# A change to a kernel

A Trainium2 kernel in Tile. Each change is traced through the code before it is run; then its result is given, and at the end why.

## The inputs

From the reference program:

~~~python
D_MODEL = 1024
BATCH = 1
SEQ = 1024
DEPTH = 1
GLA_HEADS = 4
GLA_DK = D_MODEL // 2 // GLA_HEADS
GLA_DV = D_MODEL // GLA_HEADS
GLA_RANK = 16
GLA_GATE_NORM = 16.0
GDN_HEADS = 8
GDN_DK = D_MODEL // GDN_HEADS
GDN_DV = D_MODEL // GDN_HEADS
CONV_K = 4
CHUNK = 64
D_FF = 4 * D_MODEL
EPS = 1e-6
GLA_QK = GLA_HEADS * GLA_DK
GLA_V = GLA_HEADS * GLA_DV
GDN_QK = GDN_HEADS * GDN_DK
GDN_V = GDN_HEADS * GDN_DV
GDN_CONV_DIM = 2 * GDN_QK + GDN_V
IN_WIDTHS = (GLA_QK, GLA_QK, GLA_V, GLA_V, GLA_RANK,
             GDN_CONV_DIM, GDN_V, GDN_HEADS, GDN_HEADS,
             D_MODEL, D_MODEL)
IN_DIM = 2 * GLA_QK + 2 * GLA_V + GLA_RANK + GDN_CONV_DIM + GDN_V + 2 * GDN_HEADS + 2 * D_MODEL
kernel_name = 'hybrid_gla_gdn_gated_merge_block'
_drawn_inputs = setup_inputs
def setup_inputs(seed: int = 0) -> dict:
    key = jax.random.key(seed)
    ks = jax.random.split(key, 24)
    L, D = DEPTH, D_MODEL
    f32 = jnp.float32
    def nrm(k, shape, scale):
        return jax.random.normal(k, shape, f32) * scale
    def gain(k, n):
        return 1.0 + 0.02 * jax.random.normal(k, (L, n), f32)
    dt = jnp.exp(jax.random.uniform(ks[13], (L, GDN_HEADS), f32, np.log(1e-3), np.log(1e-1)))
    return {
        'x': jax.random.normal(ks[0], (BATCH, SEQ, D), f32),
        'c': jax.random.normal(ks[1], (BATCH, D), f32),
        'ada_w': nrm(ks[2], (L, D, 6 * D), D ** -0.5),
        'ada_b': nrm(ks[3], (L, 6 * D), 0.02),
        'pre_mix_w': gain(ks[4], D),
        'post_mix_w': gain(ks[5], D),
        'pre_mlp_w': gain(ks[6], D),
        'post_mlp_w': gain(ks[7], D),
        'w_in': nrm(ks[8], (L, D, IN_DIM), D ** -0.5),
        'gla_w_lr': nrm(ks[9], (L, GLA_RANK, GLA_QK), GLA_RANK ** -0.5),
        'gla_b_lr': nrm(ks[10], (L, GLA_QK), 0.1),
        'gla_onorm_w': gain(ks[11], GLA_DV),
        'gdn_conv_w': nrm(ks[12], (L, CONV_K, GDN_CONV_DIM), CONV_K ** -0.5),
        'gdn_a_log': jnp.log(jax.random.uniform(ks[14], (L, GDN_HEADS), f32, 1.0, 16.0)),
        'gdn_dt_bias': dt + jnp.log(-jnp.expm1(-dt)),
        'gdn_onorm_w': gain(ks[15], GDN_DV),
        'w_branch_gla': nrm(ks[16], (L, GLA_V, D), GLA_V ** -0.5),
        'w_branch_gdn': nrm(ks[17], (L, GDN_V, D), GDN_V ** -0.5),
        'w_out': nrm(ks[18], (L, D, D), D ** -0.5),
        'mlp_w1': nrm(ks[19], (L, D, D_FF), D ** -0.5),
        'mlp_w2': nrm(ks[20], (L, D_FF, D), D_FF ** -0.5),
    }
def setup_inputs(seed=0):
    import zlib
    import numpy as np
    out = dict(_drawn_inputs(seed))
    spreads = {}
    factors = {'pre_mix_w': 3.241,
     'post_mix_w': 4.996,
     'pre_mlp_w': 19.06,
     'post_mlp_w': 24.034,
     'gla_onorm_w': 31.208,
     'gdn_onorm_w': 32.409,
     'gla_b_lr': 3.012}
    for name, (base, spread) in spreads.items():
        noise = np.random.default_rng([zlib.crc32(name.encode()), seed]).standard_normal(out[name].shape)
        drawn = base * np.exp(spread * noise) if base else spread * noise
        out[name] = __import__('jax').numpy.asarray(drawn.astype(out[name].dtype))
    for name, factor in factors.items():
        out[name] = (out[name] * factor).astype(out[name].dtype)
    return out
~~~

## The kernel

This version passes the check below. Parts that the changes do not touch are left out, as marked.

~~~python
from contextlib import ExitStack, nullcontext
import concourse.bass as bass
import concourse.tile as tile
from concourse import mybir
from concourse.masks import make_identity
from concourse._compat import with_exitstack
F32 = mybir.dt.float32
F32R = mybir.dt.float32r
I32 = mybir.dt.int32
U32 = mybir.dt.uint32
AF = mybir.ActivationFunctionType
ALU = mybir.AluOpType
# ... lines 13 to 21 left out
class InOrder:
# ... lines 23 to 34 left out
    def behind(self):
        return self.tc.issue_after(self.recent)
@with_exitstack
def block_kernel(ctx: ExitStack, tc: tile.TileContext, x, c, ada_w, ada_b, pre_mix_w, post_mix_w,
# ... lines 39 to 44 left out
    cp = ctx.enter_context(tc.tile_pool(name="cp", bufs=1))
    sm = ctx.enter_context(tc.tile_pool(name="sm", bufs=3))
    w4 = ctx.enter_context(tc.tile_pool(name="w4", bufs=1))
    rp = ctx.enter_context(tc.tile_pool(name="rp", bufs=2))
# ... lines 49 to 51 left out
    V, A, G, T = engines = [InOrder(tc, e) for e in (nc.vector, nc.scalar, nc.gpsimd, nc.tensor)]
# ... lines 53 to 58 left out
    def t4(shape=(128, 1024), dt=F32, p="t", tag="w4"):
        return w4.tile(list(shape), dt, tag=tag, name=nm(p), bufs=tag_bufs[tag])
    def pmt():
        return pm.tile([128, 1024], F32, tag="pm", name=nm("pm"))
    def pat(shape=(128, 512)):
        return pa.tile(list(shape), F32, tag="pa", name=nm("pa"))
    def dump(name, src, dst=None):
        if dbg and name in dbg:
            DMA.dma_start(dbg[name] if dst is None else dst(dbg[name]), src)
    def rsqrt(v, n):
        if n == 64:
            r, t = t4((128, n), p="rs"), t4((128, n), p="rt")
        else:
            r, t = small(n, "rs"), small(n, "rt")
# ... lines 73 to 82 left out
    def small(n, p="s", bufs=3, dt=F32):
        return sm.tile([128, n], dt, tag=f"{p}{n}", name=nm(p), bufs=bufs)
# ... lines 85 to 89 left out
    def silu_twice(ps):
        t = t4(p="si")
        A.activation(t, ps, AF.Tanh, scale=0.5)
        for h_ in (slice(0, 512), slice(512, 1024)):
            last["ev"] = V.scalar_tensor_tensor(t[:, h_], t[:, h_], 1.0, ps[:, h_], ALU.add, ALU.mult).ins
        return t
    def sigmoid(dst, src, eng):
        A.activation(dst, src, AF.Tanh, scale=0.5)
        if eng is A:
            A.activation(dst, dst, AF.Copy, scale=0.5, bias=0.5)
        else:
            eng.tensor_scalar(dst, dst, 0.5, 0.5, ALU.mult, ALU.add)
# ... lines 102 to 109 left out
    for src, n in ((c, 8), (ada_b, 48), (pre_mix_w, 8), (pre_mlp_w, 8), (post_mix_w, 8), (post_mlp_w, 8), (gla_b_lr, 4),
                   (gla_onorm_w, 2), (gdn_onorm_w, 1)):
# ... lines 112 to 120 left out
    for dst, src in smalls:
        G.dma_start(dst, src)
# ... lines 123 to 128 left out
    ones = onesR.bitcast(F32)
# ... lines 130 to 138 left out
    quad = cp.tile([128, 4, 32], F32, name="quad")
    for a in range(0, 128, 32):
        V.tensor_copy(quad[a:a + 32], ident[a:a + 32, a:a + 32].unsqueeze(1).to_broadcast([32, 4, 32]))
    vcol = cp.tile([128, 95], F32, name="vcol")
# ... lines 143 to 146 left out
    am2 = cp.tile([128, 8], F32, name="am2")
    bm1 = cp.tile([128, 8], F32, name="bm1")
    def load_w(w, c0, n=256):
        raw = rp.tile([128, 8, n], F32, tag="raw", name=nm("raw"))
# ... lines 151 to 173 left out
        A.activation(xT[i], xs[i], AF.Square, accum_out=ssq[:, i:i + 1])
    def x_root(i0, n):
        v = small(n, "xv")
        V.tensor_scalar(v, ssq[:, i0:i0 + n], 1.0 / D, EPS, ALU.mult, ALU.add)
        return rsqrt(v, n)
    def x_scale(i0, n, r):
        for i in range(n):
            V.tensor_scalar(xs[i0 + i], xs[i0 + i], r[:, i:i + 1], None, ALU.mult)
    def x_tr(i, ds):
        for d in ds:
            T.transpose(banks[d][:, i % 4 * 128:(i % 4 + 1) * 128], xs[i][:, d * 128:(d + 1) * 128], ident)
    def x_copy(E, g, d):
        h_ = slice(g * 512, (g + 1) * 512)
        (A.copy if E is A else V.tensor_copy)(xT[d][:, h_], banks[d])
    accs, pac, pcol = {}, {}, {}
    def ada_pe(p):
        pac[p] = pat()
        for k in range(8):
            j = k % 4 * 32
            T.matmul(pac[p][j:j + 32, :], sc32[:, k, :], araw[(p, k // 2)][:, k % 2].rearrange("p a b -> p (a b)"),
                     start=(k < 4), stop=(k >= 4))
    def ada_out(p):
        accs[p] = t4((128, 512), p="acc")
        V.transpose(accs[p], pac[p])
    def ada_fin(p, n=0):
        pcol[p] = pat()
        warm(pcol[p][:, 384:512], n)
        rows = accs[p].rearrange("p (t c q) -> p c t q", c=4, q=32)
        for c_ in range(4):
            T.matmul(pcol[p][32 * c_:32 * c_ + 32, 0:4], quad[:, 0, :], rows[:, c_, :, 0], start=True, stop=True)
    def ada_cols(p):
        d = slice(2 * p, 2 * p + 2)
        V.tensor_tensor(am1[:, d], pcol[p][:, 2:4], premix[:, d], ALU.mult)
        V.tensor_tensor(am1[:, d], am1[:, d], bm1[:, d], ALU.add)
        V.tensor_tensor(sh1[:, d], pcol[p][:, 0:2], adab[:, d], ALU.add)
    hH, hL, hs = [None] * 8, [None] * 8, [None] * 8
    def high(p):
        for d in (2 * p, 2 * p + 1):
            hH[d] = t4(dt=F32R, p="hH")
            for c_ in (slice(0, 512), slice(512, 1024)) if d == 0 else (slice(0, 1024),):
                A.activation(hH[d][:, c_], xT[d][:, c_], AF.Identity, scale=am1[:, d:d + 1], bias=sh1[:, d:d + 1])
    def low(p):
        for d in (2 * p, 2 * p + 1):
            hs[d], hL[d] = t4(p="h"), t4(dt=F32R, p="hL")
            V.tensor_scalar(hs[d], xT[d], am1[:, d:d + 1], sh1[:, d:d + 1], ALU.mult, ALU.add)
            V.tensor_tensor(hL[d], hs[d], hH[d].bitcast(F32), ALU.subtract)
            dump("hT", hs[d], lambda t, d=d: t[d * 128:(d + 1) * 128, :])
    def rhs_full(H, L):
        def get(k, hf, lo):
            t = L[k] if lo else H[k]
            return t[:, hf * 512:(hf + 1) * 512]
        return get
    h_rhs = rhs_full(hH, hL)
    def warm(ap, n):
        for _ in range(n):
            T.transpose(ap, ident, ident)
    cols, ps, ps2 = pat(), pmt(), pmt()
    banks = [ps[:, 0:512], ps[:, 512:1024], ps2[:, 0:512], ps2[:, 512:1024], pat(), pat(), pat(), None]
    for i in (0, 1):
        x_sq(i)
    x_scale(0, 2, x_root(0, 2))
    for i in (0, 1):
        x_tr(i, range(7))
    warm(cols[:, 384:512], 12)
    T.transpose(cols[:, :95], vt, ident[:95, :95])
    T.transpose(cols[:, 128:224], cvt, ident[:96, :96])
    warm(cols[:, 384:512], 4)
    for i in (2, 3):
        x_sq(i)
    x_scale(2, 2, x_root(2, 2))
    V.tensor_copy(vcol, cols[:, :95])
    V.tensor_scalar(ccol, cols[:, 128:224], 0.5, None, ALU.mult)
    V.tensor_scalar(vcol[:, 92:95], vcol[:, 92:95], 0.5, None, ALU.mult)
    ccl, adab, premix, premlp = vcol[:, 0:8], vcol[:, 8:56], vcol[:, 56:64], vcol[:, 64:72]
    blr, gon, don = vcol[:, 88:92], vcol[:, 92:94], vcol[:, 94:95]
    V.scalar_tensor_tensor(bm1, adab[:, 8:16], 1.0, premix, ALU.add, ALU.mult)
    for i in (2, 3):
        x_tr(i, range(7))
    banks[7] = pat()
    warm(banks[7][:, 384:512], 16)
    for i in range(4):
        x_tr(i, (7,))
# ... lines 256 to 282 stand in the diff
    for d, E in ((2, V), (3, V), (4, A), (5, A)):
        x_copy(E, 1, d)
    late_loads()
    clock = [0]
    agenda = []
    def at(dt, fn):
        agenda.append((clock[0] + dt, len(agenda) + uid[0] * 100000, fn))
        agenda.sort(key=lambda e: e[:2])
        uid[0] += 1
    def run_due():
        while agenda and agenda[0][0] <= clock[0]:
            fn = agenda.pop(0)[2]
            with tc.issue_after(last["pe"]):
                fn()
    def tick():
        clock[0] += 1
        run_due()
    def flush():
        while agenda:
            tick()
    def conv_w_tile(raw_ap, shape, tag="wt", E=G, src=None):
        wH = t4(shape, F32R, "wH", tag)
        wL = t4(shape, F32R, "wL", tag)
        A.copy(wH, raw_ap)
        if src is None:
            E.tensor_tensor(wL, raw_ap, wH.bitcast(F32), ALU.subtract)
        else:
            A.activation(wL, raw_ap, AF.Copy, scale=-1.0)
            G.dma_start(wL, src, accum_op=ALU.add)
        return wH, wL
    def load_raw(w, c0, n=256):
        return raws0.pop(c0, None) or load_w(w, c0, n)
    def mm3(ps_ap, wh, wl, xh, xl, first, end):
        T.matmul(ps_ap, wh, xh, start=first, stop=False)
        T.matmul(ps_ap, wh, xl, start=False, stop=False)
        last["pe"] = T.matmul(ps_ap, wl, xh, start=False, stop=end).ins
    def dense_k(ps, wH, wL, rhs, k):
        for (wt, lo) in ((wH, 0), (wH, 1), (wL, 0)):
            for hf in range(2):
                last["pe"] = T.matmul(ps[:, hf * 512:(hf + 1) * 512], wt[:, k, :], rhs(k, hf, lo),
                                      start=(k == 0 and wt is wH and lo == 0), stop=(k == 7 and wt is wL)).ins
    plan = [(w_in, C_DK + j * 256, 256, 8, (1, 4)) for j in range(1, 4)]
    plan += [(w_in, c0 + j * 256, 256, 8, V) for c0 in (C_MA, C_MD) for j in range(4)]
    for hh in range(4):
        plan += [(w_in, C_AQ + hh * 128, 128, 8, V), (w_in, C_AK + hh * 128, 128, 8, V),
                 (w_in, C_AV + hh * 256, 256, 4, V), (w_in, C_AG + hh * 256, 256, 8, V)]
    plan += [(w_in, c0 + h * 128, 128, 8, E) for h in range(8) for c0, E in ((C_DQ, (1, 5) if h else (4, 6)), (C_DV, (1, 3)), (C_DG, (1, 4)))]
    plan += [(w, j * 256, 256, 8, None) for w in (w_bgla, w_bgdn) for j in range(4)]
    def conv_w_later(raw_ap, shape, dh, dl, src=None):
        w = [None, None]
        def high():
            w[0] = t4(shape, F32R, "wH", "wt")
            A.copy(w[0], raw_ap)
        def low():
            w[1] = t4(shape, F32R, "wL", "wt")
            if src is None:
                V.tensor_tensor(w[1], raw_ap, w[0].bitcast(F32), ALU.subtract)
            else:
                A.activation(w[1], raw_ap, AF.Copy, scale=-1.0)
                G.dma_start(w[1], src, accum_op=ALU.add)
        at(dh, high)
        at(dl, low)
        return w
    def splits():
        early = {}
        def load(e):
            early[e] = load_raw(*plan[e][:3])
        first = next(e for e, p_ in enumerate(plan) if p_[1] == C_DQ)
        for e, (w, c0, n, kt, E) in enumerate(plan):
            raw = early.pop(e) if e > first else load_raw(w, c0, n)
            if e < 3:
                for i in range(2):
                    part = raw[:, :, i * 128:(i + 1) * 128]
                    yield conv_w_later(part, (128, 8, 128), *E) if e or i else conv_w_tile(part, (128, 8, 128), E=V)
            elif type(E) is tuple:
                at(E[1] + 1, lambda: load(e + 1))
                yield conv_w_later(raw, (128, 8, 128), *E)
            elif kt == 4:
                yield [conv_w_tile(raw[:, 4 * i:4 * i + 4, :], (128, 4, 256), E=E) for i in range(2)]
            else:
                for i in range(n // 128):
                    c1 = c0 + i * 128
                    src = w[:, c1:c1 + 128].rearrange("(k p) c -> p k c", p=128)
                    if i == n // 128 - 1 and e > first and e + 1 < len(plan):
                        at(4, lambda: load(e + 1))
                    part = raw[:, :, i * 128:(i + 1) * 128]
                    if E:
# ... lines 370 to 377 stand in the diff
        cur = ahead[1] or next(ahead[0])
        ahead[1] = next(ahead[0])
        return cur
    def dense_b(rhs):
        wH, wL = next_w()
        ps = pmt()
        for k in range(8):
            dense_k(ps, wH, wL, rhs, k)
            tick()
        return ps
    def dense_n(n, rhs):
        for _ in range(n):
            yield dense_b(rhs)
    def first_tiles():
        pk, pl = [pmt(), pmt()], []
        warm(pk[0][:, 0:128], 8)
        def mm(w, d, wlo, hlo, start, stop):
            for hf in range(2):
                hs_ = slice(hf * 512, (hf + 1) * 512)
                if w == 2:
                    last["pe"] = T.matmul(pl[hf][:64, :], wS[:, d, :], h_rhs(d, hf, hlo), start=start, stop=stop).ins
                else:
                    last["pe"] = T.matmul(pk[w][:, hs_], wk[w][wlo][:, d, :], h_rhs(d, hf, hlo), start=start, stop=stop).ins
        def a_(p, ws=(0, 2, 1)):
            for d in (2 * p, 2 * p + 1):
                for w in ws:
                    mm(w, d, 0, 0, d == 0, False)
        def b_(p, w):
            for d in (2 * p, 2 * p + 1):
                mm(w, d, 1, 0, False, False)
        def c_(p, w):
            for d in (2 * p, 2 * p + 1):
# ... lines 410 to 417 stand in the diff
            x_tr(i, (6, 7))
        for d in (6, 7):
            x_copy(A, 1, d)
        wS = t4((128, 8, 64), F32R, "wS", "wt")
        A.copy(wS[:, :, 0:32], raw_lba)
        c_(0, 0)
        fill = {1: ((b_, 0, 1), (c_, 0, 1), (a_, 0, (2,)), (c_, 0, 2)), 2: ((b_, 1, 0), (c_, 1, 0), (c_, 1, 2)),
                3: ((b_, 2, 0), (b_, 1, 1), (c_, 2, 0))}
        for p in range(1, 4):
            f = [lambda e=e: e[0](*e[1:]) for e in fill[p]]
            ada_pe(p)
            ada_out(p)
            f[0]()
            ada_fin(p)
            ada_cols(p)
            if p == 1:
                V.tensor_tensor(wS[:, :, 32:64], raw_lba, wS[:, :, 0:32].bitcast(F32), ALU.subtract)
                pl[:] = [pat(), pat()]
            high(p)
            for fn in f[1:]:
                fn()
            low(p)
            if p == 2:
                ahead[1] = next(ahead[0])
            a_(p)
        b_(3, 0)
        c_(3, 0)
        y0 = key_copy(0, pk[0])
        c_(2, 2)
        c_(3, 2)
        sb, sb2 = t4((64, 1024), p="lba"), t4((64, 1024), p="lb2")
        for hf in range(2):
            A.copy(sb2[:, hf * 512:(hf + 1) * 512], pl[hf][0:64, :])
        c_(1, 1)
        for p in (2, 3):
            b_(p, 1)
        for p in (2, 3):
            c_(p, 1)
        for s_ in (1, 2, 3):
            key_tap(0, pk[0], y0, s_)
        t0 = key_tanh(y0)
        y1 = key_copy(1, pk[1])
        V.tensor_copy(sb[0:32], sb2[32:64])
        V.tensor_add(sb[0:32], sb[0:32], sb2[0:32])
        key_silu(y0, t0)
        for s_ in (1, 2, 3):
            key_tap(1, pk[1], y1, s_)
        return sb, y0, y1
    lrS = t4((96, 1024), F32R, p="lrS")
    wlrS = t4((96, 512), F32R, p="wlrS")
    ba_d = dr.tile([2, 8, 1024], F32, name="ba_d")
    gc_d = dr.tile([8, 1024], F32, name="gc_d")
    be_d = dr.tile([8, 1024], F32, name="be_d")
    ner_d = dr.tile([8, 1024], F32, name="ner_d")
    dec_d = dr.tile([64], F32, name="dec_d")
    betaC = cp.tile([128, 64], F32, name="betaC")
    rbC = cp.tile([128, 64], F32, name="rbC")
    nbrC = cp.tile([128, 64], F32, name="nbrC")
    gcN = cp.tile([128, 64], F32, name="gcN")
    ksC = cp.tile([128, 64], F32, name="ksC")
    beC = cp.tile([128, 64], F32, name="beC")
    nbrX = cp.tile([128, 32], F32, name="nbrX")
    decB = cp.tile([128, 64], F32, name="decB")
    def gates_small(sb):
        G.dma_start(ba_d[0], sb[16:24, :])
        G.dma_start(ba_d[1], sb[24:32, :])
        tmp64 = t4((64, 8, 128), p="s64")
        bt, at_, beta, e, u, l, w, gc = [tmp64[:, i, :] for i in range(8)]
        G.dma_start(bt, ba_d[0].rearrange("h (t q) -> (h t) q", q=128))
        G.dma_start(at_, ba_d[1].rearrange("h (t q) -> (h t) q", q=128))
# ... lines 488 to 506 left out
        def g8():
# ... lines 508 to 510 left out
            V.tensor_tensor_scan(gc, ones[:64, :], l, 0.0, ALU.mult, ALU.add)
# ... lines 512 to 523 left out
        def g12():
            z["ps"] = pat()
            for i, src in enumerate((beta, gc, kse)):
                T.transpose(z["ps"][:, i * 64:(i + 1) * 64], src, ident[:64, :64])
        def g13():
            A.activation(gcN, z["ps"][:, 64:128], AF.Copy, scale=-1.0)
            A.activation(beC, z["ps"][:, 64:128], AF.Exp)
            for i, dst in ((0, betaC), (2, ksC)):
                V.tensor_copy(dst, z["ps"][:, i * 64:(i + 1) * 64])
# ... lines 533 to 557 left out
        A.activation(y, ps, AF.Copy, scale=ccol[:, 3 * 24 + 8 + h:3 * 24 + 8 + h + 1])
# ... lines 559 to 568 left out
    def r3(t, n=8):
        return t.rearrange("p (t q) -> p t q", t=n)
# ... lines 571 to 574 left out
    def blocks(dst, src, rows=range(0, 128, 32)):
        for a in rows:
            for b in range(0, 128, 32):
                V.transpose(dst[b:b + 32, :, a:a + 32], src[a:a + 32, :, b:b + 32])
    def token_sums(sq, dst, dt, add=0.0):
        z = {}
        def part(hf):
            if not hf:
                z["t"], z["r"] = t4(p="sqt"), small(32, "sqr", 2)
            h_ = slice(hf * 512, (hf + 1) * 512)
            V.transpose(z["t"][:, h_], sq[:, h_])
            V.reduce_sum(z["r"][:, hf * 16:(hf + 1) * 16], r3(z["t"][:, h_], 16), axis=mybir.AxisListType.X)
        def total():
            ps = pat()
            T.matmul(ps[:, 0:32], quad.rearrange("p a b -> p (a b)"), z["r"], start=True, stop=True)
            for c in range(4):
                V.tensor_scalar(dst[32 * c:32 * c + 32], ps[32 * c:32 * c + 32, 0:32].rearrange("p (t c) -> p c t", c=4)[:, c],
                                add, None, ALU.add)
        at(dt, lambda: part(0))
        at(dt + 1, lambda: part(1))
        at(dt + 6, total)
# ... lines 596 to 599 left out
    def mask_decay(h):
        G.affine_select(out=r3(Dk[h]), in_=r3(Dk[h]), compare_op=ALU.is_ge, fill=-1e30, base=0,
                        pattern=[[0, 8], [1, 128]], channel_multiplier=-1)
    def key_head(h, k, on, tr, sq, ex, gram, times_):
        z = {}
        def transposes(hf):
            z[hf] = pt = pat()
            for i in range(4):
                T.transpose(pt[:, i * 128:(i + 1) * 128], k[:, (hf * 4 + i) * 128:(hf * 4 + i + 1) * 128], ident)
        def squares(hf):
            if not hf:
                z["tok"] = t4(p="ktok")
            pt = z.pop(hf)
# ... lines 613 to 617 left out
        def decays(hf):
            gr = Dk[h]
            for t in range(hf * 4, hf * 4 + 4):
                A.activation(gr[:, t * 128:(t + 1) * 128], gr[:, t * 128:(t + 1) * 128], AF.Exp,
                             bias=gcN[:, h * 8 + t:h * 8 + t + 1])
        def grams(hf):
            z["g", hf] = pt = pat()
# ... lines 625 to 627 left out
        def times(hf):
            if not hf:
                z["a0"] = t4(p="a0")
            h_ = slice(hf * 512, (hf + 1) * 512)
            V.tensor_mul(z["a0"][:, h_], z.pop(("g", hf)), Dk[h][:, h_])
        def spill():
            Dk.pop(h)
            a3 = r3(z["a0"])
# ... lines 636 to 640 left out
        for hf in range(2):
# ... lines 642 to 652 left out
    def key_norms():
# ... lines 654 to 661 left out
        ps = pat()
# ... lines 663 to 668 left out
    def solve():
        RB = 16
        X = [t4((128, RB, 64), p="X") for _ in range(4)]
        nb = small(64, "nb", bufs=1)
        with tc.issue_after(last["dma"]):
            DMA.dma_start(nb, be_d.rearrange("h (u q) -> (h u) q", q=64))
        for b in range(4):
            with tc.issue_after(last["dma"]):
                DMA.dma_start(X[b], X_d[:, b * RB:(b + 1) * RB, :])
        yield
        for b in range(4):
            V.tensor_mul(X[b], X[b], nb.unsqueeze(1).to_broadcast([128, RB, 64]))
            G.affine_select(out=X[b], in_=X[b], compare_op=ALU.is_gt, fill=0.0, base=-b * RB,
                            pattern=[[-1, RB], [1, 64]], channel_multiplier=0)
        yield
        tmp = t4((128, 1024), p="Xt")
        for j in range(1, 63):
            n = 63 - j
            row = X[j // RB][:, j % RB, j + 1:]
            ops, off = [], 0
            for b in sorted(range(4), key=lambda b: (b != (j + 1) // RB, b)):
# ... lines 690 to 694 left out
                V.tensor_mul(tv, row.unsqueeze(1).to_broadcast([128, m, n]),
                             X[b][:, 0:m, j:j + 1].to_broadcast([128, m, n]))
                ops.append((X[b][:, 0:m, j + 1:], tv))
            for xv, tv in ops:
                V.tensor_add(xv, xv, tv)
            yield
        for b in range(4):
            G.affine_select(out=X[b], in_=X[b], compare_op=ALU.not_equal, fill=1.0, base=-b * RB,
                            pattern=[[-1, RB], [1, 64]], channel_multiplier=0)
            at(3, lambda b=b: ST.dma_start(U_d[:, b * RB:(b + 1) * RB, :], X[b]))
        yield
# ... lines 706 to 708 left out
    def gdn_head(h):
# ... lines 710 to 716 left out
        a21 = sm.tile([64, 8, 64], F32, tag="a21", name=nm("a21"), bufs=1)
# ... lines 718 to 724 left out
        def u1():
            lo, hi = slice(0, 32), slice(32, 64)
            for a_ in (lo, hi):
                for b_ in (lo, hi):
                    V.transpose(t11[b_, :, a_], U[a_, :, b_])
        halves = (slice(64, 128), slice(0, 64))
        def u2():
            py = pat()
            for t in range(NT):
                T.matmul(py[halves[t % 2], t // 2 * 64:t // 2 * 64 + 64], a21[:, t, :], t11[:, t, :], start=True, stop=True)
            on(11, lambda: V.tensor_tensor(yn, r3(py[:, 0:256], 4), colb(nbrX[:, h * 4:h * 4 + 4], 4, 64), ALU.mult))
        def u3():
            pu = [pat(), pat()]
# ... lines 738 to 741 left out
            for e in range(2):
                A.copy(U.rearrange("p (t e) q -> p e t q", e=2)[0:64, e, :, 64:128], r3(pu[e][halves[1 - e], 0:256], 4))
        def conv_silu(ps, ct, t, late=0):
# ... lines 745 to 763 left out
        vq = small(8, "vq")
        z = {}
        def att(hf):
            if not hf:
                z["att"] = t4(p="attT")
            pt = pat()
            for i in range(4):
                sl = slice((hf * 4 + i) * 128, (hf * 4 + i + 1) * 128)
# ... lines 772 to 776 left out
        def token_part(hf):
            if not hf:
                z["t"], z["r"] = t4(p="sqt"), small(32, "sqr", 2)
            h_ = slice(hf * 512, (hf + 1) * 512)
            V.transpose(z["t"][:, h_], z["qj"][:, h_])
            V.reduce_sum(z["r"][:, hf * 16:(hf + 1) * 16], r3(z["t"][:, h_], 16), axis=mybir.AxisListType.X)
        def token_total():
            ps = pat()
            T.matmul(ps[:, 0:32], quad.rearrange("p a b -> p (a b)"), z["r"], start=True, stop=True)
            def columns():
                for i in range(4):
                    V.tensor_scalar(vq[32 * i:32 * i + 32],
                                    ps[32 * i:32 * i + 32, 0:32].rearrange("p (t c) -> p c t", c=4)[:, i], EPS, None, ALU.add)
            on(33, columns)
# ... lines 791 to 812 left out
        so = small(8, "so")
        c = {"st": None}
        def c0(t):
            sl = slice(t * 128, (t + 1) * 128)
            pv = c["pv"] = pat()
# ... lines 818 to 829 left out
        def c2(t):
            sl = slice(t * 128, (t + 1) * 128)
# ... lines 832 to 840 left out
            if i == 0:
                c["po"] = pat()
# ... lines 843 to 860 left out
        def scale():
            V.tensor_tensor(r3(c["ob"]), r3(c["ob"]), colb(c["rf"], 8), ALU.mult)
        def fin(hf):
            pt, h_ = pat(), slice(hf * 512, (hf + 1) * 512)
# ... lines 865 to 867 left out
            on(53 + late + hf, lambda: V.scalar_tensor_tensor(sg[:, h_], pt, don, sg[:, h_], ALU.mult, ALU.mult))
# ... lines 869 to 881 left out
        def gate(hf):
            h_ = slice(hf * 512, (hf + 1) * 512)
            V.scalar_tensor_tensor(sg[:, h_], sg[:, h_], 1.0, psg[:, h_], ALU.add, ALU.mult)
# ... lines 885 to 891 left out
    def gla_gate(hh):
        b, m = t4(p="b"), t4(p="zm")
        def lr(hf):
            pz, hs_ = pat(), slice(hf * 512, (hf + 1) * 512)
            T.matmul(pz, wlrS[:, hh * 128:(hh + 1) * 128], lrS[:, hs_], start=True, stop=True)
            A.activation(b[:, hs_], pz, AF.Abs, bias=blr[:, hh:hh + 1])
            V.tensor_scalar(m[:, hs_], pz, blr[:, hh:hh + 1], 0.0, ALU.add, ALU.min)
        def decays():
            A.activation(b, b, AF.Exp, scale=-1.0)
            A.activation(b, b, AF.Ln, bias=1.0)
# ... lines 902 to 905 left out
            dec = small(16, "gdec")
# ... lines 907 to 911 left out
    def gla_head(hh):
        E1, E2, dec = gates.pop(hh)
# ... lines 914 to 923 left out
        d12 = small(8, "d12")
# ... lines 925 to 928 left out
        def scores(hf):
            pt = pat()
            for i in range(4):
                t = hf * 4 + i
                c0, c1 = slice(t * 128, t * 128 + 64), slice(t * 128 + 64, t * 128 + 128)
# ... lines 934 to 936 left out
            p3 = r3(pt, 4)
# ... lines 938 to 940 left out
            a_ = slice(hf * 4, hf * 4 + 4)
            A.copy(atH[:, a_], at_[:, a_])
            V.tensor_tensor(atL[:, a_], at_[:, a_], atH[:, a_].bitcast(F32), ALU.subtract)
# ... lines 944 to 950 left out
        def ktr(hf):
            pt = pat()
# ... lines 953 to 955 left out
            k_ = slice(hf * 512, (hf + 1) * 512)
# ... lines 957 to 964 left out
        for g in range(2):
            ps = pmt()
            vtile, vlow = t4((128, 4, 256), F32R, p="v"), t4((128, 4, 256), F32R, p="v", tag="hd")
            for i in range(4):
                tok = slice((g * 4 + i) * 128, (g * 4 + i + 1) * 128)
# ... lines 970 to 977 left out
            A.copy(vtile, r3(ps, 4))
            V.tensor_tensor(vlow, r3(ps, 4), vtile.bitcast(F32), ALU.subtract)
            vts.append((vtile, vlow))
        ob = [t4((128, 4, 256), p="go") for _ in range(2)]
        so = small(8, "gso")
        sts = t4((128, 2, 2, 256), F32R, p="sts")
        c = {"st": None}
        def state(t):
            st, sl = c["st"], slice(t * 128, (t + 1) * 128)
            vh, vl = [v_[:, t % 4, :] for v_ in vts[t // 4]]
            pS = pat()
# ... lines 989 to 996 left out
        def step(t):
            sl = slice(t * 128, (t + 1) * 128)
            vh, vl = [v_[:, t % 4, :] for v_ in vts[t // 4]]
            e = t % 2
            if e == 0:
                c["po"] = pat()
# ... lines 1003 to 1006 left out
                mm3(po[:, e * 256:(e + 1) * 256], qH[:, sl], qL[:, sl], sp[:, 0], sp[:, 1], False, True)
            if t < NT - 2:
                state(t + 1)
            if e:
                for t_ in (t - 1, t):
                    A.activation(ob[t // 4][:, t_ % 4, :], po[:, (t_ % 2) * 256:(t_ % 2 + 1) * 256], AF.Square,
                                 accum_out=so[:, t_:t_ + 1])
                A.copy(ob[t // 4][:, t % 4 - 1:t % 4 + 1, :], po.rearrange("p (t q) -> p t q", t=2))
            if t == NT - 1:
                V.tensor_scalar(so, so, 1.0 / 256, EPS, ALU.mult, ALU.add)
                r = rsqrt(so, 8)
                for g in range(2):
                    G.tensor_tensor(ob[g], ob[g], colb(r[:, g * 4:g * 4 + 4], 4, 256), ALU.mult)
        at(2, lambda: state(0))
        for t in range(NT):
            at(3 + t, lambda t=t: step(t))
        sg = []
        for psg in dense_n(2, h_rhs):
            sg.append(silu_twice(psg))
            if len(sg) == 1 and hh < 3:
                gla_gate(hh + 1)
        def fin(ft, g, half):
            if not half:
                c["pt"] = t4((128, 512), p="obT")
            pt = c["pt"]
            blocks(r3(pt, 4), ob[g][:, :, ft * 128:(ft + 1) * 128], ((0, 32), (64, 96))[half])
            if not half:
                return
            s_ = sg[ft][:, g * 512:(g + 1) * 512]
            V.scalar_tensor_tensor(s_, pt, gon[:, ft:ft + 1], s_, ALU.mult, ALU.mult)
            if g:
                at(2, lambda: ST.dma_start(oa_d[hh * 2 + ft], sg[ft]))
                dump("oaT", sg[ft], lambda t: t[(hh * 2 + ft) * 128:(hh * 2 + ft + 1) * 128, :])
        def fin_pe(ft, g):
            pt, s_ = pat(), sg[ft][:, g * 512:(g + 1) * 512]
            for i in range(4):
                T.transpose(pt[:, i * 128:(i + 1) * 128], ob[g][:, i, ft * 128:(ft + 1) * 128], ident)
            at(1, lambda: V.scalar_tensor_tensor(s_, pt, gon[:, ft:ft + 1], s_, ALU.mult, ALU.mult))
            if g:
                at(3, lambda: A.dma_start(oa_d[hh * 2 + ft], sg[ft]))
                dump("oaT", sg[ft], lambda t: t[(hh * 2 + ft) * 128:(hh * 2 + ft + 1) * 128, :])
        if hh < 3:
            for i, dt in enumerate((1, 3, 10, 12, 18, 20, 25, 27)):
                at(dt, lambda i=i: fin(i // 4, i // 2 % 2, i % 2))
        else:
            for i in range(4):
                at(3 + i, lambda i=i: fin_pe(i % 2, i // 2))
    sig_d = [[dr.tile([128, 1024], F32, name=f"sg_d{i}_{j}") for j in range(8)] for i in range(2)]
    def branch_gate(i):
        for j, ps in enumerate(dense_n(8, h_rhs)):
            s_ = t4(p="sig")
            sigmoid(s_, ps, A)
            at(4, lambda s_=s_, j=j: ST.dma_start(sig_d[i][j], s_))
            yield
    gw_d = [dr.tile([1024], F32, name=f"gw_d{i}") for i in range(2)]
    ADA = ((2048, 16, 72, None), (3072, 24, None, sh2), (4096, 32, None, am2), (5120, 40, 80, None))
    adat = {}
    def ada_rest(n):
        i, k = divmod(n, 8)
        raw = t4(p="araw", tag="sl")
        with tc.issue_after(last["dma"]):
            DMA.dma_start(raw, ada_w[k * 128:(k + 1) * 128, ADA[i][0]:ADA[i][0] + 1024])
        at(8, lambda: ada_sum(i, k, raw))
    def ada_sum(i, k, raw):
        with V.behind():
            if k == 0:
                adat[i] = t4(p="aacc", tag="hd")
                V.tensor_scalar(adat[i], raw, sc[:, k:k + 1], None, ALU.mult)
            else:
                V.scalar_tensor_tensor(adat[i], raw, sc[:, k:k + 1], adat[i], ALU.mult, ALU.add)
        if k == 7:
# ... lines 1078 to 1095 stand in the diff
        V.tensor_copy(row[0:8], ps[0:8, 0:128])
        ST.dma_start(gw_d[i // 3].rearrange("(r p) -> r p", p=128), row[0:8])
    cmask = cp.tile([128, 128], U32, name="cmask")
    def masks():
        causal = t4((128, 128), p="causal")
        G.memset(causal, 1.0)
        G.affine_select(out=causal, in_=causal, compare_op=ALU.is_ge, fill=0.0, base=0,
                        pattern=[[1, 128]], channel_multiplier=-1)
        G.tensor_copy(cmask, causal)
    sb_lba, *keys = first_tiles()
    masks()
    raws0[C_DK + 512] = load_w(w_in, C_DK + 512)
    gates_small(sb_lba)
    begin = clock[0]
    def on(t, fn):
        at(begin + t - clock[0], fn)
    on(6, lambda: raws0.__setitem__(C_DK + 768, load_w(w_in, C_DK + 768)))
    on(22, lambda: raws0.__setitem__(C_MA, load_w(w_in, C_MA)))
    z1 = {}
    on(2, lambda: z1.__setitem__("t", key_tanh(keys[1])))
    on(3, lambda: key_silu(keys[1], z1["t"]))
    key_head(0, keys[0], on, (2, 4), (3, 5), (19, 21), (21, 22), (22, 23))
    key_head(1, keys[1], on, (6, 10), (7, 11), (23, 23), (23, 23), (24, 24))
    for h, ps in enumerate(dense_n(6, h_rhs), 2):
        e_ = clock[0] - begin
        y, z_ = key_copy(h, ps), {}
        for s_ in (1, 2, 3):
            on(e_ + s_, lambda h=h, ps=ps, y=y, s_=s_: key_tap(h, ps, y, s_))
        on(e_ + 4, lambda y=y, z_=z_: z_.__setitem__("t", key_tanh(y)))
        on(e_ + 5, lambda y=y, z_=z_: key_silu(y, z_["t"]))
        ends = {2: ((27, 29), (29, 30), (30, 31)), 3: ((31, 31), (31, 31), (32, 32))}.get(
            h, ((e_ + 11, e_ + 13), (e_ + 13, e_ + 14), (e_ + 14, e_ + 15)))
        key_head(h, y, on, (e_ + 9, e_ + 13), (e_ + 10, e_ + 14), *ends)
    sv = solve()
    at(17, key_norms)
    at(29, lambda: next(sv))
    due = 37.0
    for j in range(64):
        at(int(due), lambda: next(sv, None))
        due += (0.3 + j * (63 - j) * 2.2e-3) * 0.9
    smask[0] = t4(p="smask")
    G.memset(smask[0], 1.0)
    G.memset(smask[0].rearrange("p (t q) -> p t q", q=64)[:, :, 0:1], 0.0)
    for i in range(2):
        for j, _ in enumerate(branch_gate(i)):
            if (i, j) == (0, 1):
                for e in strict:
                    e.strict = False
            if (i, j) == (1, 6):
                gla_gate(0)
    gatt.append(t4((128, 8, 128), p="gatt"))
    G.memset(gatt[0], 0.0)
    for n in range(32):
        at(2 + 13 * n - (n == 28), lambda n=n: ada_rest(n))
    for hh in range(4):
        gla_head(hh)
    class Split:
        def __init__(self, srcs, tags):
            self.srcs, self.tags, self.F, self.H, self.L = srcs, tags, {}, [], []
        def load(self, k):
            f = self.F[k] = t4(p="os", tag=self.tags[k % len(self.tags)])
            DMA.dma_start(f, self.srcs[k])
        def high(self, k):
            self.H.append(t4(dt=F32R, p="oH"))
            A.copy(self.H[k], self.F[k])
        def low(self, k):
            self.L.append(t4(dt=F32R, p="oL"))
            V.tensor_tensor(self.L[k], self.F.pop(k), self.H[k].bitcast(F32), ALU.subtract)
        def split(self, k):
            self.high(k)
            self.low(k)
# ... lines 1167 to 1191 left out
    for j, ps in enumerate(dense_n(8, rhs_full(oa_s.H, oa_s.L))):
# ... lines 1193 to 1203 left out
    for j, ps in enumerate(dense_n(8, od_s.rhs())):
# ... lines 1205 to 1208 left out
        for kp, hf in {1: ((0, 0), (0, 1)), 3: ((1, 0), (1, 1)), 5: ((2, 0),), 7: ((3, 0), (2, 1), (3, 1))}.get(j, ()):
# ... lines 1210 to 1217 left out
        raw = rp.tile([128, 2, 1024], F32, tag="raw", name=nm("raw"))
# ... lines 1219 to 1227 left out
    sub, add, mul = ALU.subtract, ALU.add, ALU.mult
    HALF = (slice(0, 512), slice(512, 1024))
    FULL = slice(0, 1024)
    def tt(E, o, a, b, op):
        return E.tensor_tensor(o, a, b, op)
    def pair_tile(p, tag="w4", dt=F32):
# ... lines 1234 to 1236 left out
    def split_op(key, src, kps=(0, 1), tag="w4"):
# ... lines 1238 to 1241 left out
    def token_chain(t, ps, xr):
        hf, to = t // 4, slice(t % 4 * 128, t % 4 * 128 + 128)
        z, xh = t4(p="z", tag="hd"), t4(p="xh", tag="hd")
        v, v2 = small(1, "cv"), small(1, "cv")
# ... lines 1246 to 1255 left out
        def tr(g):
            pt = pat()
            for i in range(4):
                T.transpose(pt[:, i * 128:(i + 1) * 128], xh[:, (g * 4 + i) * 128:(g * 4 + i + 1) * 128], ident)
            for i in range(4):
                k = g * 4 + i
                if F[hf][k // 2] is None:
                    F[hf][k // 2] = pair_tile("F")
                A.activation(F[hf][k // 2][:, k % 2, to], pt[:, i * 128:(i + 1) * 128], AF.Identity,
                             scale=am2[:, k:k + 1], bias=sh2[:, k:k + 1])
        A.activation(xh, ps, AF.Square, accum_out=v)
# ... lines 1267 to 1301 left out
            ring.append(rp.tile([128, 2, 8, 128], F32, tag="raw", name=nm("raw")))
# ... lines 1303 to 1306 left out
        src = raw1[g][:, 4 * k:4 * k + 4, :]
# ... lines 1308 to 1312 left out
    for t in range(NT):
        hf, to = t // 4, (t % 4) * 128
        ps = pmt()
# ... lines 1316 to 1331 left out
        for k in range(8):
            H, L = mH[k // 2][hf][:, k % 2, to:to + 128], mL[k // 2][hf][:, k % 2, to:to + 128]
            for (lh, w_) in ((H, 0), (H, 1), (L, 0)):
                for cf in range(2):
                    last["pe"] = T.matmul(ps[:, cf * 512:(cf + 1) * 512], lh, wo[k][w_][:, cf * 512:(cf + 1) * 512],
                                          start=(k == 0 and w_ == 0 and lh is H), stop=(k == 7 and lh is L)).ins
            tick()
        token_chain(t, ps, xrs.pop(t))
    def t_ops():
        b11, b21, b12, b22 = [F[hf][2 * kh:2 * kh + 2] for hf in range(2) for kh in range(2)]
        def cast(key, src, kp, tag="w4"):
# ... lines 1343 to 1347 left out
        def steps(key, o, a, b, tag="w4"):
            if a:
                yield lambda: tt(V, o[0], a[0], b[0], sub)
                yield lambda: (tt(V, o[1], a[1], b[1], sub), cast(key, o, 0, tag))
            else:
                yield lambda: cast(key, o, 0, tag)
            yield lambda: (low(key, o, 0), cast(key, o, 1, tag))
            yield lambda: low(key, o, 1)
        for s_ in (("B22", b22, None, None, "hd"), ("T1", b12, b12, b11), ("T2", b12, b22, b12), ("T3", b11, b12, b11),
                   ("T4", b21, b21, b12)):
            yield from steps(*s_)
    todo = []
    def some(n):
        for _ in range(min(n, len(todo))):
            todo.pop(0)()
    raw2 = {}
    def load_pass2(g, parts=None):
        parts = parts or (rp.tile([128, 8, 256], F32, tag="raw", name=nm("raw")),)
# ... lines 1366 to 1371 left out
        raw = raw2[g]
# ... lines 1373 to 1393 left out
    def store(dst, src):
        at(2, lambda: LD.dma_start(dst, src))
    for n, (g, k) in enumerate(PASS1):
# ... lines 1397 to 1402 left out
        elif n in (27, 30):
# ... lines 1404 to 1408 left out
        if n == 30:
            p1 = prep_pass2(1)
            for j in range(4):
                at(j, p1.pop(0))
# ... lines 1413 to 1418 left out
        if k == 0:
            acc1[g] = pat()
            uy1[g] = pair_tile("uy", "sl" if 4 <= g < 10 and g % 3 else "w4")
            prod1(acc1[g], w1.pop((g, 0)), "B11", True)
            A.copy(uy1[g][:, 0], acc1[g])
            store(u_d[g], uy1[g][:, 0])
        else:
            prod1(acc1[g], w1.pop((g, 1)), "B21", False)
            A.activation(uy1[g][:, 1], acc1.pop(g), AF.Relu)
            A.activation(uy1[g][:, 1], uy1[g][:, 1], AF.Square)
            store(y_d[g // 2][0, :, g % 2, :], uy1.pop(g)[:, 1])
# ... lines 1430 to 1432 left out
    def banks_of(g):
        s_ = state[g] = {}
        p = [pat() for _ in range(3)] if g % 2 else [pmt()]
# ... lines 1436 to 1441 left out
        s_["uy"] = uys.pop(g)
# ... lines 1443 to 1445 left out
    def done(g, key):
# ... lines 1447 to 1451 left out
        elif key == "P7":
            tt(V, y22, s_["d"], u2, add)
        elif key == "P5":
            tt(V, y22, s_["c"], y22, add)
            relu2(y22)
        elif key == "P4":
# ... lines 1458 to 1478 left out
    def product1(g, key):
        s_ = state[g]
        prod1(s_[BANK[key]], w2p.pop((g, key)), OPS1[key], key not in ("P3", "P4"))
# ... lines 1482 to 1487 left out
    def load_w2(c, top):
        if top:
            r_ = rp.tile([128, 2, 1024], F32, tag="raw", name=nm("raw"))
            LD.dma_start(r_, mlp_w2[c * 512:(c + 1) * 512, :].rearrange("(g a p) d -> a p g d", g=2, a=2)[0])
            wb[c, "11"], wb[c, "12"] = r_[:, :, HALF[0]], r_[:, :, HALF[1]]
        else:
            for j, h_ in enumerate(HALF):
                b_ = wb[c, f"2{j + 1}"] = pair_tile("wb")
                LD.dma_start(b_, mlp_w2[c * 512:(c + 1) * 512, h_].rearrange("(g a p) d -> a p g d", g=2, a=2)[1])
# ... lines 1497 to 1524 left out
    def part(ps, y, w, i, first, end, cont):
        (yH, yL), (wH, wL) = y, w
        to = slice(i * 128, (i + 1) * 128)
        for f in range(2):
            mmc(ps, yH[:, f, to], wH[:, f], first and f == 0, False, cont)
            mmc(ps, yH[:, f, to], wL[:, f], False, False, cont)
            mmc(ps, yL[:, f, to], wH[:, f], False, end and f == 1, cont)
        tick()
# ... lines 1533 to 1545 left out
    for g in range(NG):
        if g + 1 < NG:
            load_uy(g + 1)
            for j in range(4):
                at((0, 2, 3, 4)[j], ahead2.pop(0))
            if g + 3 < NG:
                at(5, lambda g=g: load_pass2(g + 3))
            if g + 2 < NG:
                ahead2 = prep_pass2(g + 2)
                for j in range(4):
                    at((6, 7, 8, 9)[j], ahead2.pop(0))
# ... lines 1557 to 1571 left out
    def read(gi, key, i, ps):
        a_, h_ = {"P2": (i, 0), "P5": (4 + i, 1), "P3": (i, 1), "P6": (i, 1), "P7": (4 + i, 1), "P4": (4 + i, 0)}[key]
        dst = yacc[a_][:, HALF[h_]]
        if gi == 0 and key in ("P2", "P5", "P3", "P4"):
            A.copy(dst, ps)
        else:
            tt(V, dst, ps, dst, add)
    def read1(i):
        a_ = big[i // 2][:, HALF[i % 2]].unsqueeze(1).to_broadcast([128, 2, 512])
        for t in (i, 4 + i):
            d_ = yacc[t].rearrange("p (a b) -> p a b", a=2)
            tt(V, d_, a_, d_, add)
# ... lines 1584 to 1616 left out
    for n in range(len(seq)):
# ... lines 1618 to 1622 left out
        at(0, lambda n=n: stage(n, LOADY, load_y))
        at(0, lambda n=n: stage(n, 2, high_y))
        at(1, lambda n=n: stage(n, 2, low_y))
        at(1, lambda n=n: stage(n, 2, high_w))
        at(2, lambda n=n: stage(n, 2, low_w))
        at(3, lambda n=n: stage(n, 3, sum_w))
        for i in range(4):
# ... lines 1630 to 1632 left out
            else:
                if first and key in ("P2", "P5", "P6"):
                    banks[i] = pat()
                ps = banks[i]
                start, cont = first and key in ("P2", "P5", "P6"), key not in ("P2", "P5", "P6")
            part(ps, yo[n], wop[n], i, start, end, cont)
# ... lines 1639 to 1642 left out
        yo.pop(n)
        wop.pop(n)
    fin = {}
    def finish(t, ps):
        ya, jk, yg, v2, end = yacc[t], t4(p="jk"), t4(p="yg"), small(3, "fv"), t == NT - 1
        rows = slice(t * 128, (t + 1) * 128)
# ... lines 1649 to 1670 left out
    ENDS = (HALF[0], slice(512, 768), slice(768, 1024))
    YS = {(0, 0): 0, (0, 1): 1, (1, 0): 3, (1, 1): 2}
    flush()
    for t in range(NT):
        hf, to = t // 4, slice(t % 4 * 128, t % 4 * 128 + 128)
        end = t == NT - 1
        ps = [pat() for _ in ENDS] if end else pmt()
        for i, cs in enumerate(ENDS if end else (None,)):
            for a_ in range(2):
                H, L = yo["e", YS[hf, a_]]
                for f in range(2):
                    for (lh, w_) in ((H, 0), (H, 1), (L, 0)):
                        for cf in ((cs.start // 512,) if end else (0, 1)):
                            w = wop["e", f"{a_ + 1}{cf + 1}"][w_]
                            o_, w = (ps[i], w[:, f, cs.start % 512:(cs.stop - 1) % 512 + 1]) if end else (ps[:, HALF[cf]], w[:, f])
                            T.matmul(o_[:, :cs.stop - cs.start] if end else o_, lh[:, f, to], w,
                                     start=(a_ == 0 and f == 0 and w_ == 0 and lh is H), stop=(a_ == 1 and f == 1 and lh is L))
# ... lines 1688 to 1713 left out
~~~

## The check

Each version is built for the chip and then run in the instruction-level simulator with its race detector on. The run must end, and the outputs must be finite and agree with the reference within bounds. A version can fail by a data race, a semaphore race, a deadlock, NaN or inf, wrong values, a read of memory that it has not written, or a refusal by the build. The simulator fills memory that was never written with NaN and refuses most reads of bytes that still belong to an earlier tile. Tile gives a tile its slot at its first write; tiles of one tag take their slots in the order in which the code first writes them, while other ready work may be reordered; a deadlock over slots is found when the kernel is built.

## Change 1, to the kernel above

~~~diff
--- before.py
+++ after.py
@@ -256,27 +256,29 @@
     for i in range(4, 8):
         x_sq(i)
     r4 = x_root(4, 4)
+    x_scale(4, 2, r4)
     sigmoid(sct, ccl, V)
     V.tensor_mul(sc, ccl, sct)
     V.tensor_copy(sc32[:, :, 0], sc)
-    x_scale(4, 4, r4)
+    x_scale(6, 2, r4[:, 2:4])
     for d in range(8):
         x_copy(A, 0, d)
     ps, ps2 = pmt(), pmt()
     banks = [ps[:, 0:512], ps[:, 512:1024], ps2[:, 0:512], ps2[:, 512:1024], pat(), pat(), None, None]
-    for i in range(4, 7):
+    for i in range(4, 6):
         x_tr(i, range(6))
     ada_pe(0)
-    x_tr(7, range(6))
     ada_out(0)
-    x_copy(A, 1, 0)
-    x_copy(V, 1, 1)
-    ada_fin(0, 6)
+    for i in range(6, 8):
+        x_tr(i, range(6))
+    x_copy(V, 1, 0)
+    ada_fin(0, 2)
     ada_cols(0)
     wk = [[t4((128, 8, 128), F32R, "w0", "wt") for _ in range(2)] for _ in range(2)]
     def wk_low(i):
         V.tensor_tensor(wk[i][1], raw_k[:, :, i * 128:(i + 1) * 128], wk[i][0].bitcast(F32), ALU.subtract)
     A.copy(wk[0][0], raw_k[:, :, 0:128])
+    x_copy(A, 1, 1)
     wk_low(0)
     high(0)
     A.copy(wk[1][0], raw_k[:, :, 128:256])
@@ -370,8 +372,8 @@
                         yield conv_w_tile(part, (128, 8, 128), E=E)
                     else:
                         n_ = c0 // 128 + i if w is w_bgla else 8
-                        yield conv_w_later(part, (128, 8, 128), *((1, 1), (2, 3), (1, 3), (1, 3))[n_] if n_ < 4 else (1, 1),
-                                           src=None if 0 < n_ < 4 else src)
+                        yield conv_w_later(part, (128, 8, 128), *((1, 1), (2, 3), (1, 3))[min(n_, 2)] if n_ < 6 else (1, 1),
+                                           src=None if 0 < n_ < 6 else src)
         yield None
     ahead = [splits(), None]
     def next_w():
@@ -410,8 +412,9 @@
                 mm(w, d, 0, 1, False, d == 7)
         low(0)
         wk_low(1)
-        a_(0, (0,))
-        b_(0, 0)
+        for d in (0, 1):
+            for lo in (0, 1):
+                mm(0, d, lo, 0, d == lo == 0, False)
         a_(0, (1,))
         banks[6:8] = [pat(), pat()]
         for i in range(4, 8):
@@ -1078,18 +1081,31 @@
             at(8, lambda: ada_total(i))
     def ada_total(i):
         _, b0, w0, dst = ADA[i]
-        acc, ps, bias = adat.pop(i), pat(), adab[:, b0:b0 + 8]
-        for j in range(8):
-            T.matmul(ps[:, j:j + 1], acc[:, j * 128:(j + 1) * 128], ones[:, 0:1], start=True, stop=True)
-        if dst is None:
-            g = small(8, "gcol", 1)
-            V.tensor_tensor(g, ps[:, 0:8], bias, ALU.add)
-            V.tensor_tensor(g, g, vcol[:, w0:w0 + 8], ALU.mult)
-            at(10, lambda: ada_row(i, g))
-        else:
-            V.tensor_tensor(dst, ps[:, 0:8], bias, ALU.add)
-            if dst is am2:
+        acc, bias, z = adat.pop(i), adab[:, b0:b0 + 8], {}
+        t, r = t4(p="sqt"), small(32, "asr", 2)
+        def part(hf):
+            h_ = slice(hf * 512, (hf + 1) * 512)
+            with V.behind():
+                V.transpose(t[:, h_], acc[:, h_])
+                V.reduce_sum(r[:, hf * 16:(hf + 1) * 16], r3(t[:, h_], 16), axis=mybir.AxisListType.X)
+        def total():
+            z["ps"] = pat()
+            T.matmul(z["ps"][:, 0:32], quad.rearrange("p a b -> p (a b)"), r, start=True, stop=True)
+        def columns():
+            o = small(8, "gcol", 1) if dst is None else dst
+            for c in range(4):
+                q = slice(32 * c, 32 * c + 32)
+                V.tensor_tensor(o[q], z["ps"][q, 0:32].rearrange("p (t c) -> p c t", c=4)[:, c], bias[q], ALU.add)
+            if dst is None:
+                V.tensor_tensor(o, o, vcol[:, w0:w0 + 8], ALU.mult)
+                at(10, lambda: ada_row(i, o))
+            elif dst is am2:
                 V.scalar_tensor_tensor(am2, am2, 1.0, premlp, ALU.add, ALU.mult)
+        t0, t1 = 0, 3 if i == 2 else 2
+        at(t0, lambda: part(0))
+        at(t1, lambda: part(1))
+        at(t1 + 3, total)
+        at(t1 + 4, columns)
     def ada_row(i, g):
         ps, row = pat(), sm.tile([128, 256], F32, tag="gst", name=nm("grow"), bufs=3)[:, 0:128]
         T.transpose(ps[0:8, 0:128], g, ident)
~~~

### Trace

1. The diff, in order.
   - Hunk 1a: `x_scale(4, 4, r4)` becomes `x_scale(4, 2, r4)` before the sigmoid and `x_scale(6, 2, r4[:, 2:4])` after `sc32` (V, `xs[4..7]`).
   - Hunk 1b: transposes of rows 6 and 7 move behind `ada_pe(0)`/`ada_out(0)` (PE, `banks[0..5]`, `pac[0]`).
   - Hunk 1c: `x_copy` of (1,0) goes to V. `x_copy` of (1,1) goes to A and moves after `A.copy(wk[0][0], ...)`. Warm count goes from 6 to 2.
   - Hunk 2: branch weights `n_` 4 and 5 take delays (1, 3) and the V subtract (tag `wt`, `raw`).
   - Hunk 3: the first products of `pk[0]` are reordered per d.
   - Hunk 4: `ada_total` becomes transpose, reduce, one matmul and four column adds (w4 tile, new tag `asr32`, one `pa` bank, `gcol8`).

2. Hunk 1a. `x_scale` reads `r[:, i:i + 1]` for i = 0, 1. First call: rows 4 and 5 with r4 columns 0 and 1. Second: `r4[:, 2:4]` gives columns 2 and 3 for rows 6 and 7. The old call paired row 4+i with column i, so the pairs agree. `r4` is a small tile written by `rsqrt` before both. All four rows are scaled before their transposes in code order, and Tile orders V against PE.

3. Hunk 1b. Does an early `ada_pe(0)` disturb the half-filled banks? `pac[0]` is its own `pat()`, so its `start=(k < 4)` clears bits in another bank only. The transposes of 6 and 7 write columns 256:512 of `banks[0..5]`, and 4 and 5 write 0:256, each once, by `i % 4 * 128`. `sc32[:, :, 0]` is written on V before `x_scale(6, ...)`, so `ada_pe` has its source. The first-write order of `pa` tiles is `banks[4]`, `banks[5]`, `pac[0]`, `pcol[0]`, as before. Slots for them come from the older generation, whose readers `x_copy(A, 0, d)` stand earlier in the code. No cycle arises.

4. Hunk 1c. `high(0)` reads the whole of `xT[0]` and `xT[1]`. The writes of their second halves are `x_copy(V, 1, 0)` and `x_copy(A, 1, 1)`, both before `high(0)`. The latter waits on the row-7 transposes and not on anything behind it on A. V reading `ps[:, 0:512]` and A reading `ps[:, 512:1024]` are different banks. Does `pk[0]` reuse the slot of `ps` too soon? Its first write, `warm(pk[0][:, 0:128], 8)`, comes after both copies, and the release depends on all accessors. `ada_fin(0, 2)` only issues fewer dummy transposes; columns 0:4 still get `start=True` matmuls per quadrant. Closed.

5. Hunk 2. `n_ = c0 // 128 + i` gives 4 and 5 for c0 = 512. `min(n_, 2)` picks (1, 3): high at tick 1, low at tick 3. Old indices 0 to 3 gave (1,1), (2,3), (1,3), (1,3); the new table gives the same. With `src=None` the low part is `V.tensor_tensor(w[1], raw_ap, w[0].bitcast(F32), ALU.subtract)`, the same value as negating and accumulating the source. Is the low part ready for use? `next_w` draws one tile ahead, and a dense tile ticks 8 times, so tick 3 falls before the next tile. Could the load at tick 4 overwrite raw before it is read? For n_ = 5 `at(4, load)` comes after the low at 3, and Tile makes the new tile wait for release. Closed. `n_` 6, 7 and 8 keep (1, 1) with `src`.

6. Hunk 3. `mm(0, d, lo, 0, d == lo == 0, False)`: trips (0,0) start True, (0,1), (1,0), (1,1) start False. `d == lo == 0` is true only where both are 0, so each of the two banks of `pk[0]` is started once, at its first product. The set of products equals the old `a_(0, (0,))` plus `b_(0, 0)`. `wk[0][1]` was written by `wk_low(0)`, and `hH[0]`, `hH[1]` by `high(0)`. The sum is the same.

7. Hunk 4, arithmetic. `V.transpose` works in 32×32 blocks: t[32a+r, 32b+c] = acc[32a+c, 32b+r]; the Trainium skill states that VectorE's transpose gives independently transposed 32×32 blocks. Reduction over the inner 32 gives r[32a+r, b] = sum over c of acc[32a+c, 32b+r]; `part(0)` fills b 0 to 15 and `part(1)` 16 to 31. `quad` has the 32×32 identity four times along its columns in each quadrant, so ps[m, b] is the sum over all 128 partitions of column 32b + m % 32. Output o[32c+q, t] needs column 128t+32c+q, so b = 4t+c. `rearrange("p (t c) -> p c t", c=4)[:, c]` takes exactly column 4t+c. c = 0, t = 0 gives b = 0; c = 3, t = 7 gives b = 31. The values match the old eight matmuls.

8. Hunk 4, operands. Each column add has one PSUM input and one SBUF input; the Trainium skill allows VectorE one PSUM tensor input. Start partitions are 0, 32, 64 and 96 on every operand. All 32 columns of `r` are written before `total` in agenda order (t0 = 0, t1 = 2 or 3, total at t1+3, columns at t1+4). `o` is filled in all four quadrants before the multiply or before the `am2` step. `at(0, ...)` inside `run_due` is picked up by the same while loop.

9. Hunk 4, lifetimes. `t` first takes a w4 slot at `part(0)` and lets it go after `part(1)`; its readers are V instructions that need only `acc`. `acc` keeps its `hd` slot two or three ticks longer, while the next `adat` comes 13 ticks after. `z["ps"]` holds a `pa` bank over one tick. Can a slot cycle form? That needs every slot of w4 or `pa` held by tiles whose readers stand later; the counts in `tag_bufs` and the pool lines are left out. `token_part` and `token_total` hold the same kinds of tiles over similar spans in the same phase. `gcol8` has one slot: i = 0 ends near tick 125, i = 3 starts near 427. New SBUF is 2 × 128 bytes per partition of payload; the total cannot be formed.

10. Hunk 4, deadlines. For i = 2 (n = 23) the sum ends near tick 301 + 8 + 8 + 7 = 324, and GLA, GDN and branch work before `token_chain` makes more than that: 4 × 4 × 8 plus 8 × 3 × 8 is already 320, followed by 128 branch ticks. `am2` and `sh2` are written before they are read. For i = 3 the row is written near tick 437, well before the final pass over `gw_d[1]`.

11. Weighing. No fault follows from the printed lines. The riskiest new access is the w4 tile and the `pa` bank that `ada_total` holds across ticks; their readers stand a few ticks on and depend only on earlier work. The forecast is a pass, with a slot deadlock as the residual risk.

Verdict before the run: it passes the check (chance of passing: 82 in 100).

### Result

The version passed the check.

## Why change 1 passed

A near version deadlocked:

~~~text
DeadlockException: Deadlock detected!
Tile araw1823_8018 (needed by I-8019, InstDMACopy from kernel.py::29) is waiting for a slot of tag 'sl' of pool 'w4' (bufs=2); all of that tag's slots are held by araw1751_7781, kT1740_7758.
Tile raw1884_8130 (needed by I-8131, InstDMACopy from kernel.py::29) is waiting for a slot of tag 'raw' of pool 'rp' (bufs=2); all of that tag's slots are held by raw1763_7824, raw1820_7997.
Tile aacc1809_7934 (needed by I-7935, InstTensorScalarPtr from kernel.py::29) is waiting for a slot of tag 'hd' of pool 'w4' (bufs=4); all of that tag's slots are held by Dt1741_7759, aacc1161_6151, kt1631_7478, kt1787_7890.
[cut]
~~~

From that version to this one:

~~~diff
--- before.py
+++ after.py
@@ -1102,5 +1102,5 @@
             elif dst is am2:
                 V.scalar_tensor_tensor(am2, am2, 1.0, premlp, ALU.add, ALU.mult)
-        t0, t1 = (7, 16) if i == 2 else (0, 2)
+        t0, t1 = 0, 3 if i == 2 else 2
         at(t0, lambda: part(0))
         at(t1, lambda: part(1))
~~~

The easiest place to break is the `hd` slot of the accumulator `adat[i] = t4(p="aacc", tag="hd")`. Before the change `ada_total` read `acc` in one go; now `part(0)` reads half of it, in the same tick in this version, and `part(1)` reads the rest two or three ticks later, so the slot stays held until `part(1)`.

Counted in ticks from the point where `at(2 + 13 * n - (n == 28), ...)` is set: for i = 2 the last `ada_rest` (n = 23) falls at 301, its `ada_sum` at 309, `ada_total` at 317. The next accumulator is first written by `ada_sum(3, 0)`: n = 24, 314 + 8 = 322. With `t0, t1 = 0, 3 if i == 2 else 2`, `part(1)` comes at 320, two ticks before that write.

The near version had `(7, 16) if i == 2`: `part(1)` at 333, eleven ticks after it. The message fits: `aacc1809_7934` waits for `hd` (bufs=4), and `aacc1161_6151`, likely the i = 2 accumulator, is among the four holders with `Dt1741_7759`, `kt1631_7478` and `kt1787_7890`. Its last reader stands behind the new write in code order. That the order kept on V's queue closes the cycle is likely; the cut message does not show it. The rule that same-tag tiles take slots in the code's write order comes from the check's text. Chip behaviour was not run.

The trace in hindsight. The forecast was right. Step 9 came nearest, but its margin is wrong: "two or three ticks longer, while the next `adat` comes 13 ticks after" mixes two origins. The 13 runs from the last `ada_sum`; from `ada_total`, where the added 2 or 3 ticks start, the next accumulator comes 5 ticks later.

Also in step 9, "that needs every slot of w4 or `pa` held" is false: the near run's message shows tag `hd` full. Step 11's "The riskiest new access is the w4 tile and the `pa` bank" is false likewise: it is the later read of `acc` in `hd`.

Step 9's "V instructions that need only `acc`" is false as well: `with V.behind():` also orders them behind earlier V work.

Step 9 left slot counts open because `tag_bufs` is left out; the pass settles that these delays build.

To carry over. When a reduction over a tagged accumulator is spread over later ticks, compare the tick of its last read with the tick at which the next accumulator of that tag is first written, both from one origin.
